# Hybrid model layers: feed-forward, recurrent, convolution, sparse attention and memory attention

A Trainium2 kernel in Tile, and a series of changes to it. Each change is traced through the code, then its result is given.

The kernel runs a sequence of stages over 256 tokens of width 1024, kept as two resident tiles `s.X[t]` of 128 partitions. Each stage reads a normalised, transposed copy `xT`, and weights stream in through `wload`; `split` divides operands into a high and a low `float32r` part, and `mm3` accumulates three products in PSUM. `mix1` and `mix2` compute their branches as nested functions whose tiles come from pools with a fixed number of slots per tag, and ScalarE and VectorE evacuate the PSUM banks. In `mix2` the block compression, convolution, sparse attention and memory attention results are merged by `branch` into `mg`, which `out_proj` turns into the update of `s.X`. The framework derives all semaphores from tile accesses, and a tile gets its slot at its first write.

## The inputs

The reference program's inputs, by name, type and shape:

~~~text
x: float32 [1, 256, 1024]
mem: float32 [1, 256, 1024]
ffn1_norm: float32 [1, 1024]
ffn1_w_in: float32 [1, 1024, 5632]
ffn1_w_out: float32 [1, 2816, 1024]
mix_norm: float32 [1, 1024]
mem_norm: float32 [1, 1024]
w_in: float32 [1, 1024, 2048]
lru_conv_w: float32 [1, 4, 512]
lru_conv_b: float32 [1, 512]
lru_a_w: float32 [1, 8, 64, 64]
lru_a_b: float32 [1, 8, 64]
lru_x_w: float32 [1, 8, 64, 64]
lru_x_b: float32 [1, 8, 64]
lru_lambda: float32 [1, 512]
moba_q_norm: float32 [1, 64]
moba_k_norm: float32 [1, 64]
mem_w_kv: float32 [1, 1024, 512]
mem_q_norm: float32 [1, 64]
mem_k_norm: float32 [1, 64]
w_out: float32 [1, 1024, 1024]
ffn2_norm: float32 [1, 1024]
ffn2_w_in: float32 [1, 1024, 5632]
ffn2_w_out: float32 [1, 2816, 1024]
mem_2: float32 [1, 256, 1024]
positions_2: int32 [1, 256]
ffn1_norm_pre_2: float32 [2, 1024]
ffn1_norm_post_2: float32 [2, 1024]
ffn1_w_in_2: float32 [2, 1024, 5632]
ffn1_w_out_2: float32 [2, 2816, 1024]
mix_norm_pre_2: float32 [2, 1024]
mix_norm_post_2: float32 [2, 1024]
mem_norm_2: float32 [2, 1024]
w_mix_in_2: float32 [2, 1024, 6424]
conv_w_2: float32 [2, 3, 512]
cmp_pos_k_2: float32 [2, 32, 64]
cmp_pos_v_2: float32 [2, 32, 64]
cmp_k_w1_2: float32 [2, 2048, 256]
cmp_k_b1_2: float32 [2, 256]
cmp_k_w2_2: float32 [2, 256, 64]
cmp_v_w1_2: float32 [2, 2048, 256]
cmp_v_b1_2: float32 [2, 256]
cmp_v_w2_2: float32 [2, 256, 64]
w_mem_kv_2: float32 [2, 1024, 1024]
w_branch_conv_2: float32 [2, 512, 1024]
w_branch_nsa_2: float32 [2, 512, 1024]
w_branch_mem_2: float32 [2, 512, 1024]
w_mix_out_2: float32 [2, 1024, 1024]
ffn2_norm_pre_2: float32 [2, 1024]
ffn2_norm_post_2: float32 [2, 1024]
ffn2_w_in_2: float32 [2, 1024, 5632]
ffn2_w_out_2: float32 [2, 2816, 1024]
~~~

## The kernel

This version passes the check below. Parts that the changes do not touch are left out, as marked.

~~~python
import math
from types import SimpleNamespace
from contextlib import ExitStack
import numpy as np
import concourse.bass as bass
import concourse.tile as tile
from concourse import mybir
from concourse._compat import with_exitstack
F32 = mybir.dt.float32
FR = mybir.dt.float32r
I32 = mybir.dt.int32
AF = mybir.ActivationFunctionType
ALU = mybir.AluOpType
AX = mybir.AxisListType.X
PS = bass.MemoryType.PSUM
MUL, ADD, SUB, MAX = ALU.mult, ALU.add, ALU.subtract, ALU.max
S, D, NG = 256, 1024, 11
EPS = 1e-6
GK = math.sqrt(2.0 / math.pi)
GC = 0.044715
HUGE = float(2.0 ** 100)
WQ = 6
class Dense:
    def __init__(s, ctx, tc, A, out):
        s.tc, s.nc, s.A, s.out = tc, tc.nc, A, out
        e = ctx.enter_context
        s.mk = e(tc.tile_pool(name="mk", bufs=1))
        s.cp = e(tc.tile_pool(name="cp", bufs=1))
        s.gp = e(tc.tile_pool(name="gp", bufs=2))
        s.wp = e(tc.tile_pool(name="wp", bufs=8))
        s.wfp = e(tc.tile_pool(name="wfp", bufs=5))
        s.xp = e(tc.tile_pool(name="xp", bufs=2))
        s.tp = e(tc.tile_pool(name="tp", bufs=4))
        s.ps = e(tc.tile_pool(name="ps", bufs=2, space=PS))
    def small(s, name, n=1, bufs=None):
        return s.tp.tile([128, n], F32, name=name, bufs=bufs)
    def tr_bank(s):
        return s.ps.tile([128, 4, 128], F32, name="tr")
    def pin(s):
        return s.ps.tile([128, 512], F32, name="pin")
    def acc(s):
        return s.ps.tile([128, 512], F32, name="acc", bufs=4)
    def transposes(s, src, n):
        p, idn = s.tr_bank(), s.idn
        if src.dtype == FR:
            p, idn = p.bitcast(FR), s.idr
        for j in range(n):
            s.nc.tensor.transpose(p[:, j], src[:, j * 128:(j + 1) * 128], idn)
        return p
    def split(s, h, l, src):
        s.nc.scalar.activation(h, src, AF.Copy)
        s.nc.vector.tensor_tensor(l, src, h.bitcast(F32), op=SUB)
# ... lines 53 to 58 left out
    def times(s, a, c, name):
        o = s.small(name)
        s.nc.vector.tensor_scalar(o, a, float(c), None, op0=MUL)
        return o
    def bcast_row(s, row):
        g = s.gp.tile([128, D], F32, name="G")
        s.nc.sync.dma_start(g, bass.AP(tensor=row.tensor, offset=row.offset, ap=[[0, 128], [1, D]]))
        return g
    def wload(s, src, n=1024):
        wf = s.wfp.tile([128, 1024], F32, name="wf")
        s.nc.sync.dma_start(wf[:, :n], src)
        return wf
    def halves(s, src, n=1024, pool=None):
        out = []
        pool = pool or s.wp
        for i in range(2):
            wf = s.wload(src[:, i * n:i * n + n], n)
            h = pool.tile([128, 1024], FR, name="wh")
            l = pool.tile([128, 1024], FR, name="wl")
            s.split(h[:, :n], l[:, :n], wf[:, :n])
            out.append((h, l))
        return out
    def mm3(s, p, ah, al, wh, wl, start, stop):
        mm = s.nc.tensor.matmul
        mm(p, ah, wh, start=start, stop=False)
        mm(p, ah, wl, start=False, stop=False)
        mm(p, al, wh, start=False, stop=stop)
    def setup(s):
        nc, A, cp = s.nc, s.A, s.cp
        s.X = [cp.tile([128, D], F32, name=f"x{t}") for t in range(2)]
        s.idn = cp.tile([128, 128], F32, name="idn")
        with s.tc.tile_pool(name="jt", bufs=1) as jt:
            jp = jt.tile([128, 128], I32, name="jp")
            nc.gpsimd.iota(jp, pattern=[[1, 128]], base=0, channel_multiplier=-1)
            nc.vector.tensor_scalar(s.idn, jp, 0.0, None, op0=ALU.is_equal)
        s.mh = cp.tile([128, 16], F32, name="mh")
        nc.vector.memset(s.mh, -0.5)
        s.half = cp.tile([128, 1], F32, name="half")
        self = s
        def late():
            with s.tc.tile_pool(name="lt", bufs=1) as lp:
                consts(lp)
        def consts(lp):
            s.idr = cp.tile([128, 128], FR, name="idr")
            nc.scalar.activation(s.idr, s.idn, AF.Copy)
            jp = lp.tile([128, 256], I32, name="jp")
            nc.gpsimd.iota(jp, pattern=[[1, 256]], base=-128, channel_multiplier=-1)
            df = lp.tile([128, 256], F32, name="df")
            nc.vector.tensor_copy(df, jp)
            up = lp.tile([128, 256], F32, name="up")
            nc.vector.tensor_scalar(up, df, 0.0, -HUGE, op0=ALU.is_gt, op1=MUL)
            s.tri = cp.tile([128, 2, 128], FR, name="tri")
            for h in range(2):
                nc.scalar.activation(s.tri[:, h], up[:, 128:], AF.Copy)
            s.dist = cp.tile([128, 256], FR, name="dist")
            nc.vector.tensor_tensor(s.dist, df, up, op=ADD)
            s.sel = cp.tile([128, 2, 64], F32, name="sel")
            ji = lp.tile([128, 2, 64], I32, name="ji")
            nc.gpsimd.iota(ji, pattern=[[1, 2], [2, 64]], base=0, channel_multiplier=-1)
            nc.vector.tensor_scalar(s.sel, ji, 0.0, None, op0=ALU.is_equal)
            mi = lp.tile([128, 2, 16], I32, name="mi")
            nc.gpsimd.iota(mi, pattern=[[-128, 2], [16, 16]], base=31, channel_multiplier=-1)
            s.cm = cp.tile([128, 2, 16], F32, name="cm")
            nc.vector.tensor_scalar(s.cm, mi, 0.0, None, op0=ALU.is_le)
            nc.vector.memset(s.cm[:, :, 15:16], 0.0)
            s.cb = cp.tile([128, 2, 16], F32, name="cb")
            nc.vector.tensor_scalar(s.cb, s.cm, 1.0, 1e30, op0=SUB, op1=MUL)
            bi = lp.tile([128, 8], I32, name="bi")
            nc.gpsimd.iota(bi, pattern=[[-16, 8]], base=0, channel_multiplier=1)
            b0 = lp.tile([128, 8], F32, name="b0")
            nc.vector.tensor_scalar(b0, bi, 0.0, None, op0=ALU.is_ge)
            s.bm = cp.tile([128, 8], F32, name="bm")
            nc.vector.tensor_scalar(s.bm, bi, 16.0, None, op0=ALU.is_lt)
            nc.vector.tensor_tensor(s.bm, s.bm, b0, op=MUL)
            s.cos2 = cp.tile([128, 2, 16], F32, name="cos2")
            s.sin2 = cp.tile([128, 2, 16], F32, name="sin2")
            pi = lp.tile([128, 2], I32, name="pi")
            nc.sync.dma_start(pi, A["pos"])
            pf = lp.tile([128, 2], F32, name="pf")
            nc.vector.tensor_copy(pf, pi)
            fr = lp.tile([128, 8], F32, name="fr")
            nc.sync.dma_start(fr, A["freq"])
            an = lp.tile([128, 2, 8], F32, name="an")
            for t in range(2):
                nc.vector.tensor_scalar(an[:, t], fr, pf[:, t:t + 1], None, op0=MUL)
            kk = lp.tile([128, 2, 8], F32, name="kk")
            rd = lp.tile([128, 2, 8], F32, name="rd")
# ... lines 146 to 160 left out
            s.col1 = cp.tile([128, 4, 8], F32, name="col1")
            nc.sync.dma_start(s.col1, A["col1"])
            s.gcol = cp.tile([128, 4], F32, name="gcol")
            nc.sync.dma_start(s.gcol, A["gcol"])
            s.gq8 = cp.tile([128, 2], F32, name="gq8")
            nc.vector.tensor_scalar(s.gq8, s.gcol[:, 0:4:2], 0.125, None, op0=MUL)
            s.hb = cp.tile([128, 4, 2], F32, name="hb")
            nc.vector.tensor_scalar(s.hb, s.col1[:, :, 5:7], 0.5, None, op0=MUL)
            s.mg1 = cp.tile([128, 8], F32, name="mg1")
            nc.sync.dma_start(s.mg1, A["mg1"])
            s.mg2 = cp.tile([128, 2, 8], F32, name="mg2")
            nc.sync.dma_start(s.mg2, A["mg2"])
            lam = s.col1[:, :, 7]
            ng = lp.tile([128, 4], F32, name="ng")
            nc.vector.tensor_scalar(ng, lam, -1.0, None, op0=MUL)
            ab = lp.tile([128, 4], F32, name="ab")
            nc.vector.tensor_tensor(ab, lam, ng, op=ALU.min)
            ex = lp.tile([128, 4], F32, name="ex")
            nc.scalar.activation(ex, ab, AF.Exp)
            dn = lp.tile([128, 4], F32, name="dn")
            nc.vector.tensor_scalar(dn, ex, 2.0, None, op0=ADD)
            nc.vector.reciprocal(dn, dn)
            z = lp.tile([128, 4], F32, name="zz")
            nc.vector.tensor_tensor(z, ex, dn, op=MUL)
            z2 = lp.tile([128, 4], F32, name="z2")
            nc.vector.tensor_tensor(z2, z, z, op=MUL)
            sr = lp.tile([128, 4], F32, name="sr")
# ... lines 188 to 193 left out
            s.lc = cp.tile([128, 4], F32, name="lc")
            nc.vector.scalar_tensor_tensor(s.lc, sr, 2.0, ng, op0=MUL, op1=ADD)
            nc.vector.tensor_scalar(s.lc, s.lc, -4.0, None, op0=MUL)
            s.lcn = cp.tile([128, 4], F32, name="lcn")
            nc.vector.tensor_scalar(s.lcn, s.lc, -1.0, None, op0=MUL)
            s.rm = {}
            for name in ("mem1", "mem2"):
                for t in range(2):
                    m = s.wload(A[name][t * 128:(t + 1) * 128])
                    ss = lp.tile([128, 1], F32, name=f"ss{name}{t}")
                    nc.scalar.activation(m, m, AF.Square, accum_out=ss)
                    v = lp.tile([128, 1], F32, name=f"v{name}{t}")
                    nc.vector.tensor_scalar(v, ss, 1.0 / D, EPS, op0=MUL, op1=ADD)
                    r = cp.tile([128, 1], F32, name=f"r{name}{t}")
# ... lines 208 to 210 left out
    def prenorm(s, t, G, sp):
        nc = s.nc
        xh = s.xp.tile([128, 8, 128], FR, name="xh")
        xl = s.xp.tile([128, 8, 128], FR, name="xl")
        xg = sp.tile([128, D], F32, name="xg")
# ... lines 216 to 222 left out
    def prenorm_first(s, g, w):
        nc = s.nc
        nc.scalar.activation(s.half, s.mh[:, :1], AF.Copy, scale=-1.0)
        gc = s.cp.tile([128, 8], F32, name="gc0")
        xh = [s.xp.tile([128, 4, 256], FR, name="xh") for _ in range(2)]
        xl = [s.xp.tile([128, 4, 256], FR, name="xl") for _ in range(2)]
        u = []
        for i in range(4):
            if i % 2 == 0:
                u += [(s.wp.tile([128, 1024], FR, name="wh"), s.wp.tile([128, 1024], FR, name="wl")) for _ in range(2)]
# ... lines 233 to 247 left out
        for t in range(2):
            nc.sync.dma_start(s.X[t], s.A["x"][t * 128:(t + 1) * 128])
            jk = s.sp.tile([128, D], F32, name="xg")
# ... lines 251 to 254 left out
    def add_plain(s, t, acc, c):
        for n in range(2):
            d = slice(n * 512, n * 512 + 512)
            s.nc.vector.scalar_tensor_tensor(s.X[t][:, d], acc[n], c, s.X[t][:, d], op0=MUL, op1=ADD)
    def add_normed(s, t, acc, c, after, P, sp):
        nc = s.nc
        jk = sp.tile([128, D], F32, name="xg")
        y = sp.tile([128, D], F32, name="xg")
# ... lines 263 to 275 left out
    def ffn(s, wi, wo, xT, post, sp, defer=3, hook=None, u0=None):
# ... lines 277 to 279 left out
        def first(gs):
            us = [u0 if u0 and g == 0 else s.halves(wi[g, 0]) + s.halves(wi[g, 1]) for g in gs]
            todo = [(t, u, g) for u, g in zip(us, gs) for t in range(2)]
            for t, u, g in todo if u0 else sorted(todo, key=lambda a: a[0]):
# ... lines 284 to 291 left out
                th = sp.tile([128, 256], F32, name="th")
                nc.scalar.activation(th, p[:, :256], AF.Tanh, scale=rh[t])
                uu = sp.tile([128, 256], F32, name="uu")
                nc.vector.scalar_tensor_tensor(uu, th, 1.0, p[:, :256], op0=ADD, op1=MUL)
                vv = sp.tile([128, 256], F32, name="vv", bufs=4)
# ... lines 297 to 300 left out
        def turn(g):
            for t in range(2):
                q = s.transposes(V.pop((g, t)), 2)
                hh = sp.tile([128, 2, 128], FR, name=f"hh{t}", bufs=2 + t * defer)
                hl = sp.tile([128, 2, 128], FR, name=f"hl{t}", bufs=2 + t * defer)
# ... lines 306 to 372 left out
    def proj(s, xT, w, n=512):
        u = s.halves(w[0], 2 * n) + s.halves(w[1], 2 * n)
        for t in range(2):
            xh, xl, r = xT[t]
            p = s.pin()
            for k in range(8):
                wh, wl = u[k // 2]
                c = slice((k % 2) * n, (k % 2) * n + n)
                s.mm3(p[:, :n], xh[:, k], xl[:, k], wh[:, c], wl[:, c], k == 0, k == 7)
            yield t, p, r
# ... lines 383 to 400 left out
    def padded(s, mp, n, name):
        k = mp.tile([128, n, 2, 256], F32, name=name)
        s.nc.gpsimd.memset(k, 0.0)
        return k
# ... lines 405 to 409 left out
    def attention(s, items, mp, lag=(1, 2)):
        nc, P, PT = s.nc, {}, {}
        def soft(i):
# ... lines 413 to 416 left out
            P[i] = mp.tile([128, 2, W], F32, name="P", bufs=2)
            for h in range(2):
                nc.scalar.activation(P[i][:, h], sc[:, h], AF.Exp, bias=nm[:, h:h + 1], accum_out=sums[:, h:h + 1])
        def turn(i):
            n = items[i][0] // 64
            p = s.transposes(P.pop(i).rearrange("p h w -> p (h w)"), n)
            PT[i] = mp.tile([128, 4, 128], F32, name="PT", bufs=2)
            nc.vector.tensor_copy(PT[i][:, :n], p[:, :n])
        def product(i):
            items[i][3](PT.pop(i))
# ... lines 427 to 430 left out
    def mix1(s, xT, mp):
        nc, A = s.nc, s.A
        gw = s.wload(A["gatew"]).rearrange("p (i c m) -> p i c m", i=2, c=4)
        tm = lambda: mp.tile([128, 512], F32, name="tm", bufs=4)
        kmT = s.padded(mp, 2, "kmT")
        vm = [mp.tile([128, 256], F32, name=f"vm{t}") for t in range(2)]
        def memory():
            mT = s.mem_unit(A["memT1"], s.mg1, lambda i: [s.wp.tile([128, 1024], FR, name=x) for x in ("wh", "wl")])
            for t, p in s.mem_proj(mT, A["mem_w_kv"]):
                km = mp.tile([128, 256], F32, name="km")
                nc.scalar.activation(km, p[:, :256], AF.Copy, scale=s.rm["mem1", t])
                nc.scalar.activation(vm[t], p[:, 256:], AF.Copy, scale=s.rm["mem1", t])
                s.head_norm(km, 4, mp)
                q = s.transposes(km, 2)
                s.pad_evac(kmT, t, q[:, :2], s.gcol[:, 3:4])
        LX = mp.tile([128, 4, 260], F32, name="LX")
# ... lines 447 to 453 left out
        hs = mp.tile([128, 4, 256], F32, name="LV")
        def lru():
            xb = mp.tile([128, 4, 256], F32, name="xb")
# ... lines 457 to 462 left out
            tg = [mp.tile([128, 4, 256], F32, name=f"tg{i}") for i in range(2)]
# ... lines 464 to 472 left out
            a = mp.tile([128, 4, 256], F32, name="LA")
# ... lines 474 to 484 left out
            for c in (slice(0, 2), slice(2, 4)):
                e = mp.tile([128, 2, 256], F32, name="tm", bufs=4)
# ... lines 487 to 496 left out
        qT = mp.tile([128, 2, 256], F32, name="qT")
        kT = s.padded(mp, 2, "kT")
        cT = mp.tile([128, 2, 256], F32, name="cT")
        def heads():
            for t, p, r in s.proj(xT, A["w_in"][2]):
                Q3[t] = mp.tile([128, 768], F32, name="Q3", bufs=2)
                nc.scalar.activation(Q3[t][:, :512], p, AF.Copy, scale=r)
            for t, p, r in s.proj(xT, A["w_in"][3]):
                V[t] = mp.tile([128, 256], F32, name="V", bufs=2)
# ... lines 506 to 508 left out
        def turned(t):
            d = slice(t * 128, t * 128 + 128)
            q = s.transposes(Q3[t][:, :512], 4)
            nc.scalar.activation(qT[:, :, d], q[:, :2], AF.Copy, scale=s.gq8[:, 0:1])
            s.pad_evac(kT, t, q[:, 2:], s.gcol[:, 1:2])
            q = s.transposes(Q3[t][:, 512:], 2)
            nc.scalar.activation(cT[:, :, d], q[:, :2], AF.Copy, scale=s.gq8[:, 1:2])
        sl = mp.tile([128, 4, 128], FR, name="sl")
        for h in range(4):
            nc.scalar.activation(sl[:, h], s.idn, AF.Copy, scale=float(2.0 ** (-2 * (h + 1))))
        yh = [s.xp.tile([128, 8, 128], FR, name="xh") for t in range(2)]
        yl = [s.xp.tile([128, 8, 128], FR, name="xl") for t in range(2)]
        def attend(t):
            W = 128 * (t + 1)
            d = slice(t * 128, t * 128 + 128)
            Y = s.acc()
            sm = s.small("sm8", 8)
            def near(hp):
                def scores():
                    sc = s.acc().rearrange("p (h w) -> p h w", h=2)[:, :, :W]
                    nc.tensor.matmul(sc, qT[:, hp, d], kT[:, hp, :, :W], start=True, stop=False)
                    for h in range(2):
                        nc.tensor.matmul(sc[:, h], sl[:, hp * 2 + h], s.dist[:, 256 - W:], start=False, stop=h == 1)
                    return sc
                def product(PT):
                    for h in range(2):
                        hh = hp * 2 + h
                        for k in range(t + 1):
                            nc.tensor.matmul(Y[:, hh * 64:hh * 64 + 64], PT[:, h * (t + 1) + k],
                                             V[k][:, hh * 64:hh * 64 + 64], start=k == 0, stop=k == t)
                return W, scores, sm[:, hp * 2:hp * 2 + 2], product
            def far(hp):
                def scores():
                    sc = s.acc().rearrange("p (h w) -> p h w", h=2)
                    nc.tensor.matmul(sc, cT[:, hp, d], kmT[:, hp], start=True, stop=True)
                    return sc
                def product(PT):
                    for h in range(2):
                        hh = hp * 2 + h
                        for k in range(2):
                            nc.tensor.matmul(Y[:, 256 + hh * 64:320 + hh * 64], PT[:, h * 2 + k],
                                             vm[k][:, hh * 64:hh * 64 + 64], start=k == 0, stop=k == 1)
                return 256, scores, sm[:, 4 + hp * 2:6 + hp * 2], product
            s.attention([near(0), near(1), far(0), far(1)], mp)
            rc = s.small("rc8", 8)
            nc.vector.reciprocal(rc, sm)
            y = mp.tile([128, 8, 64], F32, name="Q3", bufs=2)
            nc.vector.tensor_tensor(y, Y.rearrange("p (h w) -> p h w", h=8), rc[:, :, None].to_broadcast([128, 8, 64]), op=MUL)
            q = s.transposes(y.rearrange("p h w -> p (h w)"), 4)
            s.split(yh[t][:, 4:], yl[t][:, 4:], q)
        gT = []
        def gates():
            for t, p, r in s.proj(xT, A["w_in"][1]):
                g = tm()
                nc.scalar.activation(g, p, AF.Copy, scale=r)
                y = s.gelu2(g, tm())
                gT.append(mp.tile([128, 4, 128], F32, name=f"tg{t}"))
                nc.scalar.activation(gT[t], s.transposes(y, 4), AF.Copy, scale=0.5)
        def kv2():
            s.mem_kv2(0, tm, lambda i: [mp.tile([128, 1024], FR, name=f"m{x}{i}") for x in "hl"])
# ... lines 569 to 572 left out
        memory()
        turned(1)
        attend(0)
        gates()
        attend(1)
        kv2()
        for t in range(2):
            nc.vector.tensor_tensor(gT[t], gT[t], hs[:, :, t * 128:t * 128 + 128], op=MUL)
            s.split(yh[t][:, :4], yl[t][:, :4], gT[t])
        def post(t, acc):
            for n in range(2):
                d = slice(n * 512, n * 512 + 512)
                nc.vector.tensor_tensor(s.X[t][:, d], s.X[t][:, d], acc[n], op=ADD)
        return lambda: s.out_proj(list(zip(yh, yl)), A["w_out"], (2, 3, 0, 1),
                                  lambda t, acc: (post(t, acc), s.after(t)))
    def gelu2(s, x, w):
        nc = s.nc
        nc.scalar.activation(w, x, AF.Square)
        nc.vector.tensor_scalar(w, w, GC, 1.0, op0=MUL, op1=ADD)
        nc.vector.tensor_tensor(w, w, x, op=MUL)
        nc.scalar.activation(w, w, AF.Tanh, scale=GK)
        nc.vector.scalar_tensor_tensor(w, w, 1.0, x, op0=ADD, op1=MUL)
        return w
    def head_norm(s, q, n, mp):
        nc = s.nc
        j = s.sp.tile([128, D], F32, name="xg")
# ... lines 599 to 604 left out
    def mem_kv2(s, l, tm, tiles):
        nc, A = s.nc, s.A
        for part in range(2):
            if part == 0 or l:
                mT = s.mem_unit(A["memT2"], s.mg2[:, l], tiles)
            m = s.mk.tile([128, 2, 512] if part else [128, 4, 256], F32, name="vm2" if part else "km2")
            s.mkv[l, part] = m
            for t, p in s.mem_proj(mT, A["mem_w_kv2"][l, part]):
                if part:
                    nc.scalar.activation(m[:, t], p, AF.Copy, scale=s.rm["mem2", t])
                    continue
                k = tm()
                nc.scalar.activation(k, p, AF.Copy, scale=s.rm["mem2", t])
                q = s.transposes(k, 4)
                nc.scalar.activation(m[:, :, t * 128:t * 128 + 128], q, AF.Copy)
    def rope(s, dst, src, t, mp):
        nc = s.nc
        m = src.shape[1]
        A_ = mp.tile([128, 8, 16], F32, name="ra")[:, :m]
        B_ = mp.tile([128, 8, 16], F32, name="rb")[:, :m]
# ... lines 625 to 629 left out
    def mix2(s, l, xT, mp, P, sp):
        nc, A = s.nc, s.A
        big = lambda name, dt=F32: mp.tile([128, 4, 256], dt, name=name)
        tm = lambda: mp.tile([128, 512], F32, name="tm")
# ... lines 634 to 636 left out
        cv = mp.tile([128, 4, 3], F32, name="cv")
        nc.sync.dma_start(cv, A["conv_w"][l])
        w2 = mp.tile([128, 2, 2, 128], F32, name="w2")
        nc.sync.dma_start(w2, A["cmp_w2"][l])
        pos = mp.tile([128, 2, 16], F32, name="pos")
        nc.sync.dma_start(pos, A["cmp_pos"][l])
        kv, gate, cg, v = {}, {}, {}, SimpleNamespace(pc={})
        hg = mp.tile([128, 4, 30], F32, name="hg")
        kmT, vm = s.mkv[l, 0], s.mkv[l, 1]
        bh, bl, mh, ml = ([mp.tile([128, 4, 128], FR, name=f"{x}{t}") for t in range(2)] for x in ("bh", "bl", "mh", "ml"))
        def inputs():
            for i, t, p, r in s.proj_first(xT, (A["w_kv0"][l], A["w_cg"][l])):
                if i:
                    cg[t] = tm()
                else:
                    kv[t] = mp.tile([128, 512], F32, name="kv", bufs=2)
                nc.scalar.activation(cg[t] if i else kv[t], p, AF.Copy, scale=r)
        def blocks():
            Xe = mp.tile([128, 2, 16, 30], F32, name="b4b")
            pX = s.acc().rearrange("p (k g m) -> p k g m", k=2, g=2)
            for t in range(2):
                for par in range(2):
                    for k in range(2):
                        for g in range(2):
                            nc.tensor.matmul(pX[par * 64:par * 64 + 64, k, g, t * 64:t * 64 + 64],
                                             kv[t][:, k * 128 + g * 64:k * 128 + g * 64 + 64], s.sel[:, par], start=True, stop=True)
            for k in range(2):
                for g in range(2):
                    a = pX[:, k, g]
                    src = bass.AP(tensor=a.tensor, offset=a.offset, ap=[a.ap[0], [1, 16], [8, 15]])
                    nc.vector.tensor_tensor(Xe[:, k, :, g * 15:g * 15 + 15], src, pos[:, k, :, None].to_broadcast([128, 16, 15]), op=ADD)
            v.Xh = mp.tile([128, 2, 16, 30], FR, name="b4c")
            v.Xl = mp.tile([128, 2, 16, 30], FR, name="b4d")
            s.split(v.Xh, v.Xl, Xe)
        def conv_in():
            v.VT = VT = mp.tile([128, 4, 258], F32, name="b4a")
            nc.vector.memset(VT[:, :, :2], 0.0)
            for t, p, r in s.proj(xT, A["w_u"][l]):
                nc.vector.scalar_tensor_tensor(cg[t], p, r, cg[t], op0=MUL, op1=MUL)
                nc.scalar.activation(VT[:, :, 2 + t * 128:130 + t * 128], s.transposes(cg[t], 4), AF.Copy)
        def conv():
            for t, p, r in s.proj(xT, A["w_bg"][l]):
                b = tm()
                nc.scalar.activation(b, p, AF.Copy, scale=r)
                q = s.transposes(b, 4)
                y = mp.tile([128, 4, 128], F32, name="tm")
                for c in range(4):
                    x = v.VT[:, c, t * 128:t * 128 + 130]
                    nc.scalar.activation(y[:, c], x[:, :128], AF.Copy, scale=cv[:, c, 0:1])
                    for j in range(1, 3):
                        nc.vector.scalar_tensor_tensor(y[:, c], x[:, j:j + 128], cv[:, c, j:j + 1], y[:, c], op0=MUL, op1=ADD)
                nc.vector.tensor_tensor(y, y, q, op=MUL)
                s.split(bh[t], bl[t], y)
        def hidden(k):
            v.pc[k] = s.acc()
            w = s.halves(A["cmp_w1"][l, k, 0]) + s.halves(A["cmp_w1"][l, k, 1])
            for i in range(16):
                wh, wl = w[i // 4]
                c = slice((i % 4) * 256, (i % 4) * 256 + 256)
                s.mm3(v.pc[k][:30, :256], v.Xh[:, k, i], v.Xl[:, k, i], wh[:, c], wl[:, c], i == 0, i == 15)
        def hidden_out(k):
            b1 = tm()[:30, :256]
            row = A["cmp_b1"][l, k * 256:k * 256 + 256]
            nc.sync.dma_start(b1, bass.AP(tensor=row.tensor, offset=row.offset, ap=[[0, 30], [1, 256]]))
            hx, hw = tm()[:30, :256], tm()[:30, :256]
            nc.vector.tensor_tensor(hx, v.pc[k][:30, :256], b1, op=ADD)
            s.gelu2(hx, hw)
            q = s.tr_bank()
            for j in range(2):
                nc.tensor.transpose(q[:, j, :30], hw[:, j * 128:j * 128 + 128], s.idn[:30, :30])
            nc.scalar.activation(hg[:, k * 2:k * 2 + 2], q[:, :2, :30], AF.Copy, scale=0.5)
        def keys():
            v.KT = mp.tile([128, 2, 2, 2, 256], FR, name="KT")
            for t, p, r in s.proj(xT, A["w_kv1"][l], 280):
                k = mp.tile([128, 4, 64], F32, name="tm")
                nc.scalar.activation(k, p[:, :256].rearrange("p (k w) -> p k w", w=64), AF.Copy, scale=r)
                g = s.small("g24", 24, bufs=2)
                nc.scalar.activation(g, p[:, 256:280], AF.Tanh, scale=rh[t])
                gate[t] = s.small("gate", 24, bufs=2)
                nc.vector.tensor_scalar(gate[t], g, 0.5, 0.5, op0=MUL, op1=ADD)
                s.rope(k, k, t, mp)
                k2 = k[:, :, None].to_broadcast([128, 4, 2, 64])
                kh = mp.tile([128, 4, 2, 64], FR, name="tm")
                kl = mp.tile([128, 4, 2, 64], FR, name="tm")
                s.split(kh, kl, k2)
                for i, part in enumerate((kh, kl)):
                    q = s.transposes(part.rearrange("p k d w -> p (k d w)"), 4)
                    nc.scalar.activation(v.KT[:, :, i, :, t * 128:t * 128 + 128].rearrange("p g k n -> p k g n"),
                                         q.rearrange("p (k g) n -> p k g n", k=2), AF.Copy)
        def queries():
            v.qT, v.qrT = big("b4d"), [big("b4a", FR), big("b4c", FR)]
            for t, p, r in s.proj(xT, A["w_q"][l]):
                q = mp.tile([128, 8, 64], F32, name="tm")
                nc.scalar.activation(q, p.rearrange("p (h w) -> p h w", w=64), AF.Copy, scale=r8[t])
                qr = mp.tile([128, 8, 64], F32, name="tm")
                nc.vector.tensor_copy(qr, q)
                s.rope(qr, q, t, mp)
                d = slice(t * 128, t * 128 + 128)
                nc.scalar.activation(v.qT[:, :, d], s.transposes(q.rearrange("p h w -> p (h w)"), 4), AF.Copy)
                for j in range(2):
                    hl = mp.tile([128, 4, 2, 64], FR, name="tm")
                    s.split(hl[:, :, 0], hl[:, :, 1], qr[:, j * 4:j * 4 + 4])
                    nc.scalar.activation(v.qrT[j][:, :, d], s.transposes(hl.rearrange("p h k w -> p (h k w)"), 4), AF.Copy)
        def mem_queries():
            v.qmT = big("b4b")
            for t, p, r in s.proj(xT, A["w_qm"][l]):
                q = tm()
                nc.scalar.activation(q, p, AF.Copy, scale=rq[t])
                nc.scalar.activation(v.qmT[:, :, t * 128:t * 128 + 128], s.transposes(q, 4), AF.Copy)
        def compressed_kv():
            v.kc = kc = mp.tile([128, 2, 2, 16], F32, name="kc")
            nc.vector.memset(kc, 0.0)
            pk = s.acc()
            for h in range(2):
                nc.tensor.matmul(pk[:, :30], w2[:, 0, h], hg[:, h], start=h == 0, stop=h == 1)
            for h in range(2):
                o = slice(h * 64, h * 64 + 64)
                nc.scalar.activation(kc[o, :, h, :15], pk[o, :30].rearrange("p (g n) -> p g n", g=2), AF.Copy)
            gr = mp.tile([128, 2, 8, 16], F32, name="gr")
            nc.vector.memset(gr, 0.0)
            for h in range(2):
                for g in range(2):
                    nc.vector.tensor_copy(gr[:, h, g * 4:g * 4 + 4, :15],
                                          hg[:, 2 + h, g * 15:g * 15 + 15][:, None, :].to_broadcast([128, 4, 15]))
            pv = s.acc()
            for h in range(2):
                nc.tensor.matmul(pv[:, :64], gr[:, h].rearrange("p h n -> p (h n)"), w2[:, 1, h, :64], start=h == 0, stop=h == 1)
            v.VB = VB = mp.tile([128, 8, 64], F32, name="VB")
            nc.vector.tensor_tensor(VB, pv[:, None, :64].to_broadcast([128, 8, 64]), s.bm[:, :, None].to_broadcast([128, 8, 64]), op=MUL)
        ysum = [mp.tile([128, 8, 64], F32, name="ys", bufs=2) for _ in range(2)]
        def gated(sm, t, i, Y, first):
# ... lines 768 to 776 left out
            else:
                o = mp.tile([128, 8, 64], F32, name="tm")
                nc.vector.tensor_tensor(o, Y3, cb, op=MUL)
                nc.vector.tensor_tensor(ys, ys, o, op=ADD)
        def compressed(t):
            d = slice(t * 128, t * 128 + 128)
            pc = s.acc()[:, :128].rearrange("p (h n) -> p h n", n=16)
            for j in range(4):
                nc.tensor.matmul(pc[:, j * 2:j * 2 + 2], v.qT[:, j, d], v.kc[:, j // 2], start=True, stop=True)
            e = mp.tile([128, 8, 16], F32, name="ce")
            cb = s.cb[:, t][:, None, :].to_broadcast([128, 8, 16])
            cm = s.cm[:, t][:, None, :].to_broadcast([128, 8, 16])
            nc.vector.tensor_tensor(e, pc, cb, op=ADD)
            mx = s.small("cx", 8)
            nc.vector.tensor_reduce(mx, e, axis=AX, op=MAX, negate=True)
            nc.vector.tensor_tensor(e, e, mx[:, :, None].to_broadcast([128, 8, 16]), op=ADD)
            nc.scalar.activation(e, e, AF.Exp)
            nc.vector.tensor_tensor(e, e, cm, op=MUL)
            sm = s.small("csm", 8)
            nc.vector.tensor_reduce(sm, e, axis=AX, op=ADD)
            q = s.transposes(e.rearrange("p h n -> p (h n)"), 1)
            eT = mp.tile([128, 128], F32, name="eT")
            nc.scalar.activation(eT, q[:, 0], AF.Copy)
            Y = s.acc()
            nc.tensor.matmul(Y, eT, v.VB.rearrange("p h w -> p (h w)"), start=True, stop=True)
            gated(sm, t, 0, Y, True)
        def nsa(t):
            d = slice(t * 128, t * 128 + 128)
            W = 128 * (t + 1)
            Y = [s.acc() for _ in range(2)]
            sm = s.small("ssm", 16)
            def head(h):
                def scores():
                    sc = s.acc().rearrange("p (k w) -> p k w", k=2)[:, :, :W]
                    for i in range(2):
                        nc.tensor.matmul(sc, v.qrT[h // 4][:, h % 4, d], v.KT[:, h // 4, i, :, :W], start=i == 0, stop=False)
                    nc.tensor.matmul(sc[:, :, W - 128:], s.idr, s.tri, start=False, stop=True)
                    return sc
                def product(PT):
                    for kind in range(2):
                        for k in range(t + 1):
                            vc = 256 + kind * 128 + h // 4 * 64
                            nc.tensor.matmul(Y[kind][:, h * 64:h * 64 + 64], PT[:, kind * (t + 1) + k], kv[k][:, vc:vc + 64],
                                             start=k == 0, stop=k == t)
                return W, scores, sm[:, h * 2:h * 2 + 2], product
            s.attention([head(h) for h in range(8)], mp)
            for kind in range(2):
                gated(sm[:, kind:16:2], t, 1 + kind, Y[kind], False)
        def mem(t):
            d = slice(t * 128, t * 128 + 128)
            Y = s.acc()
            sm = s.small("msm", 4)
            def pair(hp):
                def scores():
                    sc = s.acc().rearrange("p (h w) -> p h w", h=2)
                    for h in range(2):
                        nc.tensor.matmul(sc[:, h], v.qmT[:, hp * 2 + h, d], kmT[:, hp * 2 + h], start=True, stop=True)
                    return sc
                def product(PT):
                    for h in range(2):
                        hh = hp * 2 + h
                        for k in range(2):
                            nc.tensor.matmul(Y[:, hh * 128:hh * 128 + 128], PT[:, h * 2 + k], vm[:, k, hh * 128:hh * 128 + 128],
                                             start=k == 0, stop=k == 1)
                return 256, scores, sm[:, hp * 2:hp * 2 + 2], product
            s.attention([pair(0), pair(1)], mp)
            rc = s.small("mrc", 4)
            nc.vector.reciprocal(rc, sm)
            y = mp.tile([128, 4, 128], F32, name="tm")
            nc.vector.tensor_tensor(y, Y.rearrange("p (h w) -> p h w", h=4), rc[:, :, None].to_broadcast([128, 4, 128]), op=MUL)
            s.split(mh[t], ml[t], s.transposes(y.rearrange("p h w -> p (h w)"), 4))
        mts = []
        mg = [sp.tile([128, D], F32, name="xg") for _ in range(2)]
        def merged(t, h):
            k = slice(h * 4, h * 4 + 4)
            hh, hl = mts[t]
            s.split(hh[:, k], hl[:, k], s.transposes(mg[t][:, h * 512:h * 512 + 512], 4))
        def branch(at, n):
            br, yh, yl = ((0, bh, bl), (2, mh, ml), (1, bh, bl))[at]
            c = slice(n * 512, n * 512 + 512)
            ths = []
            for t, p, r in s.proj(xT, A["w_gate"][l, br, n]):
                th = mp.tile([128, 512], F32, name="th", bufs=3)
                nc.scalar.activation(th, p, AF.Tanh, scale=rh[t])
                ths.append(th)
            u = s.halves(A["w_br"][l, br, n])
            if at == 2 and n == 0:
                for t in range(2):
                    s.split(bh[t], bl[t], s.transposes(ysum[t].rearrange("p h w -> p (h w)"), 4))
            if at == 2 and n == 1:
                for t in range(2):
                    mts.append([s.xp.tile([128, 8, 128], FR, name=x) for x in ("xh", "xl")])
                for t in range(2):
                    merged(t, 0)
            for t in range(2):
                p = s.pin()
                for k in range(4):
                    wh, wl = u[k // 2]
                    d = slice((k % 2) * 512, (k % 2) * 512 + 512)
                    s.mm3(p, yh[t][:, k], yl[t][:, k], wh[:, d], wl[:, d], k == 0, k == 3)
                if at == 0:
                    nc.vector.scalar_tensor_tensor(mg[t][:, c], ths[t], 1.0, p, op0=ADD, op1=MUL)
                else:
                    nc.vector.scalar_tensor_tensor(ths[t], ths[t], 1.0, p, op0=ADD, op1=MUL)
                    nc.vector.tensor_tensor(mg[t][:, c], mg[t][:, c], ths[t], op=ADD)
        inputs()
        conv_in()
        blocks()
        hidden(0)
        conv()
        hidden(1)
        hidden_out(0)
        hidden_out(1)
        compressed_kv()
        keys()
        queries()
        compressed(0)
        mem_queries()
        mem(0)
        compressed(1)
        nsa(0)
        nsa(1)
        mem(1)
        branch(0, 0)
        branch(0, 1)
        branch(1, 0)
        branch(1, 1)
        branch(2, 0)
        branch(2, 1)
        return lambda: s.out_proj(mts, A["w_mix_out"][l], (0, 1, 2, 3),
                                  lambda t, acc: (s.add_normed(t, acc, s.half, 1.0, P, sp), s.after(t)),
                                  lambda t: merged(t, 1))
    def run(s, stop=99):
# ... lines 910 to 919 left out
        sp = s.sp = s.ctx2.enter_context(tc.tile_pool(name="sp", bufs=2))
        nxt, u0 = s.prenorm_first(stages[0][1], stages[0][2][0])
        s.mkv, s.fp = {}, None
        for i, st in enumerate(stages):
# ... lines 924 to 926 left out
            def after(t):
                if last:
                    for d in (slice(0, 512), slice(512, D)):
                        nc.sync.dma_start(s.out[t * 128:(t + 1) * 128, d], s.X[t][:, d])
                else:
                    if t == 0:
                        G[0] = s.bcast_row(stages[i + 1][1])
            def turn_next():
                if not last:
                    nxt[0]
            s.after, s.turn_next = after, turn_next
            if st[0] == "ffn":
                P = None if st[4] is None else s.bcast_row(st[4])
# ... lines 940 to 950 left out
            if st[0] == "mix1":
                with tc.tile_pool(name="m0", bufs=1, reuse_waits="tile") as lt, \
                        tc.tile_pool(name="m1", bufs=1, reuse_waits="tile") as mp:
                    tail = s.mix1(xT, Parts(mp, {}, lt, ("mh0", "mh1", "ml0", "ml1")))
            else:
                l = st[2]
                P = s.bcast_row(st[3])
                with tc.tile_pool(name="m0", bufs=1, reuse_waits="tile") as lt, \
                        tc.tile_pool(name="m2", bufs=1, reuse_waits="tile") as mp:
                    mp2 = Parts(mp, {"P": 2, "PT": 2, "tm": 4}, lt,
                                ("bh0", "bh1", "bl0", "bl1", "mh0", "mh1", "ml0", "ml1", "th"))
                    if l:
                        s.mem_kv2(l, lambda: mp2.tile([128, 512], F32, name="tm"),
                                  lambda i: [s.wp.tile([128, 1024], FR, name=x) for x in ("wh", "wl")])
# ... lines 965 to 968 left out
    def open_ffn(s):
        s.fctx = ExitStack()
        s.fp = s.fctx.enter_context(s.tc.tile_pool(name="fp", bufs=2, reuse_waits="tile"))
        s.wq = s.fctx.enter_context(s.tc.tile_pool(name="wq", bufs=WQ, reuse_waits="tile"))
    def close_ffn(s):
        if s.fp is not None:
            s.fctx.close()
        s.fp = None
class Turned:
    def __init__(s, parts, t):
        s.parts, s.c = parts, slice(t * 128, t * 128 + 128)
    def __getitem__(s, at):
        return s.parts[at[1] // 4][:, at[1] % 4, s.c]
class Memo:
    def __init__(s, f):
        s.f, s.made = f, {}
    def __getitem__(s, t):
        if t not in s.made:
            s.made[t] = s.f(t)
        return s.made[t]
class Parts:
    def __init__(s, mp, bufs, last, names):
        s.mp, s.bufs, s.last, s.names = mp, bufs, last, names
    def tile(s, shape, dt, name, bufs=None):
        pool = s.last if name in s.names else s.mp
        return pool.tile(shape, dt, name=name, bufs=s.bufs.get(name, bufs))
@with_exitstack
def dense_hybrid(ctx, tc, A, out, stop=99):
    d = Dense(ctx, tc, A, out)
    d.ctx2 = ctx
    d.run(stop)
def _cols(w):
    K, n = w.shape
    return w.reshape(K // 512, 4, 128, n).transpose(0, 2, 1, 3).reshape(K // 512, 128, 4 * n)
def _rows(w):
    K, n = w.shape
    return w.reshape(K // 256, 2, 128, n).transpose(0, 2, 1, 3).reshape(K // 256, 128, 2 * n)
def _ffn_in(w):
    f = NG * 256
    z = np.stack([w[:, :f].reshape(D, NG, 256), w[:, f:].reshape(D, NG, 256)], 2).reshape(D, NG, 512)
    return np.stack([_cols(z[:, g]) for g in range(NG)])
def _col(v):
    return v.reshape(-1, 128).T
def layout(i):
    i = {k: np.asarray(v) for k, v in i.items()}
    P = {}
    P["x"] = i["x"][0]
    P["xT"] = P["x"].T.reshape(8, 128, 256).transpose(1, 0, 2).reshape(128, 2048)
    P["f1_g"], P["mix_g"], P["f2_g"] = _col(i["ffn1_norm"][0]), i["mix_norm"][0], i["ffn2_norm"][0]
    P["f1_wi"], P["f1_wo"] = _ffn_in(i["ffn1_w_in"][0]), _rows(i["ffn1_w_out"][0])
    P["f2_wi"], P["f2_wo"] = _ffn_in(i["ffn2_w_in"][0]), _rows(i["ffn2_w_out"][0])
    w = i["w_in"][0]
    P["w_in"] = np.stack([_cols(w[:, g * 512:g * 512 + 512]) for g in range(4)])
    P["w_out"] = _rows(i["w_out"][0])
    P["mem_w_kv"] = _cols(i["mem_w_kv"][0])
    for k, n in (("1", "mem"), ("2", "mem_2")):
        m = i[n][0]
        P["mem" + k] = m
        P["memT" + k] = m.T.reshape(8, 128, 256).transpose(1, 0, 2).reshape(128, 2048)
    P["mg1"] = _col(i["mem_norm"][0])
    P["mg2"] = np.stack([_col(i["mem_norm_2"][l]) for l in range(2)], 1)
    vec = [i["lru_conv_w"][0][j] for j in range(4)] + [i["lru_conv_b"][0], i["lru_a_b"][0].reshape(512),
                                                       i["lru_x_b"][0].reshape(512), i["lru_lambda"][0]]
    P["col1"] = np.stack([_col(v) for v in vec], 2)
    P["gcol"] = np.stack([np.tile(i[n][0], 2) for n in ("moba_q_norm", "moba_k_norm", "mem_q_norm", "mem_k_norm")], 1)
    gw = np.zeros((128, 2, 4, 128), np.float32)
    for a, n in enumerate(("lru_a_w", "lru_x_w")):
        for b in range(8):
# ... lines 1037 to 1039 left out
    P["pos"] = i["positions_2"][0].reshape(2, 128).T
    f = (np.float32(500000.0) ** (-np.arange(0, 16, 2, dtype=np.float32) / np.float32(16))).astype(np.float32)
    P["freq"] = np.tile(f, (128, 1))
    for a in ("f1", "f2"):
        n = "ffn" + a[1]
        P[a + "_g2"], P[a + "_p2"] = i[n + "_norm_pre_2"], i[n + "_norm_post_2"]
        P[a + "_wi2"] = np.stack([_ffn_in(i[n + "_w_in_2"][l]) for l in range(2)])
        P[a + "_wo2"] = np.stack([_rows(i[n + "_w_out_2"][l]) for l in range(2)])
    P["mix_g2"], P["mix_p2"] = i["mix_norm_pre_2"], i["mix_norm_post_2"]
    each = lambda f: np.stack([f(l) for l in range(2)])
    wm = i["w_mix_in_2"]
    kv = 2048
    order0 = [kv + k * 128 + j for k in (0, 1, 3, 5) for j in range(128)]
    order1 = [kv + k * 128 + j for k in (2, 4) for j in range(128)] + list(range(2816, 2840))
    P["w_kv0"] = each(lambda l: _cols(wm[l][:, order0]))
    P["w_kv1"] = each(lambda l: _cols(wm[l][:, order1]))
    for n, o in (("w_u", 0), ("w_bg", 512), ("w_cg", 1024), ("w_q", 1536), ("w_qm", 2840)):
        P[n] = each(lambda l: _cols(wm[l][:, o:o + 512]))
    P["w_gate"] = each(lambda l: np.stack([np.stack([_cols(wm[l][:, 3352 + b * 1024 + n * 512:3352 + b * 1024 + n * 512 + 512])
                                                     for n in range(2)]) for b in range(3)]))
    br = [i["w_branch_conv_2"], i["w_branch_nsa_2"], i["w_branch_mem_2"]]
    P["w_br"] = each(lambda l: np.stack([np.stack([_cols(b[l][:, n * 512:n * 512 + 512])[0] for n in range(2)]) for b in br]))
    P["w_mix_out"] = each(lambda l: _rows(i["w_mix_out_2"][l]))
    P["mem_w_kv2"] = each(lambda l: np.stack([_cols(i["w_mem_kv_2"][l][:, n * 512:n * 512 + 512]) for n in range(2)]))
    P["conv_w"] = each(lambda l: np.stack([_col(i["conv_w_2"][l, j]) for j in range(3)], 2))
    ks = ("k", "v")
    P["cmp_b1"] = each(lambda l: np.concatenate([i[f"cmp_{k}_b1_2"][l] for k in ks]))
    P["cmp_pos"] = each(lambda l: np.stack([i[f"cmp_pos_{k}_2"][l].reshape(16, 128).T for k in ks], 1))
    P["cmp_w1"] = each(lambda l: np.stack([i[f"cmp_{k}_w1_2"][l].reshape(2, 8, 128, 256).transpose(0, 2, 1, 3).reshape(2, 128, 2048)
                                           for k in ks]))
    P["cmp_w2"] = each(lambda l: np.stack([np.tile(i[f"cmp_{k}_w2_2"][l].reshape(2, 128, 64).transpose(1, 0, 2), (1, 1, 2))
                                           for k in ks], 1))
    return {k: np.ascontiguousarray(v) for k, v in P.items()}
def kernel(**inputs):
    import concourse.bacc as bacc
# ... lines 1075 to 1077 left out
    for name, a in layout(inputs).items():
        arrays[f"in_{name}_dram"] = a
        A[name] = nc.dram_tensor(f"in_{name}_dram", a.shape, mybir.dt.from_np(a.dtype), kind="ExternalInput").ap()
    out = nc.dram_tensor("out_dram", (S, D), F32, kind="ExternalOutput").ap()
# ... lines 1082 to 1086 left out
~~~

## The check

Each version is built for the chip and then run in the instruction-level simulator with its race detector on. The run must end, and the outputs must be finite and agree with the reference within bounds. A version can fail by a data race (a PSUM bank conflict among them), a semaphore race, a deadlock, NaN or inf, wrong values, a read of memory that it has not written, or a refusal by the build. The simulator fills memory that was never written with NaN and refuses most reads of bytes that still belong to an earlier tile. Tile gives a tile its slot at its first write; tiles of one tag take their slots in the order in which the code first writes them, while other ready work may be reordered; a deadlock over slots is found when the kernel is built.

## Change 1, to the kernel above

This one passes the check and is taken as given; some later changes start from it.

~~~diff
--- before.py
+++ after.py
@@ -638,6 +638,8 @@
         nc.sync.dma_start(cv, A["conv_w"][l])
         w2 = mp.tile([128, 2, 2, 128], F32, name="w2")
         nc.sync.dma_start(w2, A["cmp_w2"][l])
+        b1 = mp.tile([128, 4], F32, name="b1")
+        nc.sync.dma_start(b1, A["cmp_b1"][l])
         pos = mp.tile([128, 2, 16], F32, name="pos")
         nc.sync.dma_start(pos, A["cmp_pos"][l])
         kv, gate, cg, v = {}, {}, {}, SimpleNamespace(pc={})
~~~

## Change 2, on top of change 1

~~~diff
--- before.py
+++ after.py
@@ -573,8 +573,8 @@
         memory()
         turned(1)
         attend(0)
+        attend(1)
         gates()
-        attend(1)
         kv2()
         for t in range(2):
             nc.vector.tensor_tensor(gT[t], gT[t], hs[:, :, t * 128:t * 128 + 128], op=MUL)
@@ -667,9 +667,9 @@
                     a = pX[:, k, g]
                     src = bass.AP(tensor=a.tensor, offset=a.offset, ap=[a.ap[0], [1, 16], [8, 15]])
                     nc.vector.tensor_tensor(Xe[:, k, :, g * 15:g * 15 + 15], src, pos[:, k, :, None].to_broadcast([128, 16, 15]), op=ADD)
-            v.Xh = mp.tile([128, 2, 16, 30], FR, name="b4c")
-            v.Xl = mp.tile([128, 2, 16, 30], FR, name="b4d")
-            s.split(v.Xh, v.Xl, Xe)
+            v.X = [mp.tile([128, 16, 2, 30], FR, name=x) for x in ("b4c", "b4d")]
+            for k in range(2):
+                s.split(v.X[k][:, :, 0], v.X[k][:, :, 1], Xe[:, k])
         def conv_in():
             v.VT = VT = mp.tile([128, 4, 258], F32, name="b4a")
             nc.vector.memset(VT[:, :, :2], 0.0)
@@ -693,20 +693,22 @@
             v.pc[k] = s.acc()
             w = s.halves(A["cmp_w1"][l, k, 0]) + s.halves(A["cmp_w1"][l, k, 1])
             for i in range(16):
-                wh, wl = w[i // 4]
-                c = slice((i % 4) * 256, (i % 4) * 256 + 256)
-                s.mm3(v.pc[k][:30, :256], v.Xh[:, k, i], v.Xl[:, k, i], wh[:, c], wl[:, c], i == 0, i == 15)
+                for part in range(2):
+                    c = slice((i % 4) * 256, (i % 4) * 256 + 256)
+                    nc.tensor.matmul(v.pc[k][:60, :256], v.X[k][:, i].rearrange("p k m -> p (k m)"), w[i // 4][part][:, c],
+                                     start=i + part == 0, stop=i == 15 and part == 1)
         def hidden_out(k):
-            b1 = tm()[:30, :256]
-            row = A["cmp_b1"][l, k * 256:k * 256 + 256]
-            nc.sync.dma_start(b1, bass.AP(tensor=row.tensor, offset=row.offset, ap=[[0, 30], [1, 256]]))
-            hx, hw = tm()[:30, :256], tm()[:30, :256]
-            nc.vector.tensor_tensor(hx, v.pc[k][:30, :256], b1, op=ADD)
-            s.gelu2(hx, hw)
+            e = tm()[:60, :256]
+            nc.scalar.activation(e, v.pc[k][:60, :256], AF.Copy)
             q = s.tr_bank()
+            x, w = tm()[:, :60].rearrange("p (j m) -> p j m", j=2), tm()[:, :60].rearrange("p (j m) -> p j m", j=2)
             for j in range(2):
-                nc.tensor.transpose(q[:, j, :30], hw[:, j * 128:j * 128 + 128], s.idn[:30, :30])
-            nc.scalar.activation(hg[:, k * 2:k * 2 + 2], q[:, :2, :30], AF.Copy, scale=0.5)
+                nc.tensor.transpose(q[:, j, :60], e[:, j * 128:j * 128 + 128], s.idn[:60, :60])
+            nc.scalar.activation(w, q[:, :2, 30:60], AF.Copy)
+            for j in range(2):
+                nc.vector.scalar_tensor_tensor(x[:, j], q[:, j, :30], b1[:, k * 2 + j:k * 2 + j + 1], w[:, j], op0=ADD, op1=ADD)
+            s.gelu2(x, w)
+            nc.scalar.activation(hg[:, k * 2:k * 2 + 2], w, AF.Copy, scale=0.5)
         def keys():
             v.KT = mp.tile([128, 2, 2, 2, 256], FR, name="KT")
             for t, p, r in s.proj(xT, A["w_kv1"][l], 280):
@@ -884,22 +886,22 @@
         inputs()
         conv_in()
         blocks()
+        conv()
         hidden(0)
-        conv()
         hidden(1)
         hidden_out(0)
+        branch(0, 0)
         hidden_out(1)
+        keys()
         compressed_kv()
-        keys()
         queries()
         compressed(0)
+        compressed(1)
         mem_queries()
         mem(0)
-        compressed(1)
         nsa(0)
         nsa(1)
         mem(1)
-        branch(0, 0)
         branch(0, 1)
         branch(1, 0)
         branch(1, 1)
~~~

The change packs both split parts of the block inputs into 60-row matmuls, adds the bias after the transpose from tile `b1`, and reorders calls in `mix1` and `mix2`. Two things are to be checked: whether the `tm` slots suffice for `e`, `x` and `w` in `hidden_out`, and whether column `k * 2 + j` of `b1` holds that half's biases by partition as `layout` packs `cmp_b1`.

`Parts(mp, {"P": 2, "PT": 2, "tm": 4}, lt,` gives the tag `tm` four slots. One call of `hidden_out` first writes `e`, then `w`, then `x`, which is three. Earlier holders in `mix2` are `cg[t]`, last read in `conv_in`, and the `b` and `y` tiles of `conv`; both functions come before. The second call takes its three from the fourth slot and from those of the first call as their readers end. The slots suffice.

After the transpose, partition `p` of `q[:, j]` is hidden unit `128 * j + p`. It needs element `256 * k + 128 * j + p` of the bias row. `layout` leaves that row flat, and the DMA fills `[128, 4]` in order, four consecutive elements per partition. Column `k * 2 + j` at partition `p` therefore holds element `4 * p + 2 * k + j`.

The two indices agree only at partition 0 of column 0 and partition 127 of column 3. The other 510 units get another unit's bias; column 0 holds value biases from partition 64 on. `s.gelu2(x, w)` carries this into `hg`, hence into `v.kc`, `v.VB`, `ysum` and the kernel's output: finite but wrong values.

Verdict: it gives wrong values.

Result: the version gave wrong values.

~~~text
output 0 (1, 256, 1024): relative error 2.437e-01 (under 2e-2 is asked for); farthest at (0, 161, 420): 132.59530639648438 for -10.707191467285156
~~~

## Change 3, on top of change 1

~~~diff
--- before.py
+++ after.py
@@ -573,8 +573,8 @@
         memory()
         turned(1)
         attend(0)
+        attend(1)
         gates()
-        attend(1)
         kv2()
         for t in range(2):
             nc.vector.tensor_tensor(gT[t], gT[t], hs[:, :, t * 128:t * 128 + 128], op=MUL)
@@ -667,9 +667,9 @@
                     a = pX[:, k, g]
                     src = bass.AP(tensor=a.tensor, offset=a.offset, ap=[a.ap[0], [1, 16], [8, 15]])
                     nc.vector.tensor_tensor(Xe[:, k, :, g * 15:g * 15 + 15], src, pos[:, k, :, None].to_broadcast([128, 16, 15]), op=ADD)
-            v.Xh = mp.tile([128, 2, 16, 30], FR, name="b4c")
-            v.Xl = mp.tile([128, 2, 16, 30], FR, name="b4d")
-            s.split(v.Xh, v.Xl, Xe)
+            v.X = [mp.tile([128, 16, 2, 30], FR, name=x) for x in ("b4c", "b4d")]
+            for k in range(2):
+                s.split(v.X[k][:, :, 0], v.X[k][:, :, 1], Xe[:, k])
         def conv_in():
             v.VT = VT = mp.tile([128, 4, 258], F32, name="b4a")
             nc.vector.memset(VT[:, :, :2], 0.0)
@@ -693,20 +693,22 @@
             v.pc[k] = s.acc()
             w = s.halves(A["cmp_w1"][l, k, 0]) + s.halves(A["cmp_w1"][l, k, 1])
             for i in range(16):
-                wh, wl = w[i // 4]
-                c = slice((i % 4) * 256, (i % 4) * 256 + 256)
-                s.mm3(v.pc[k][:30, :256], v.Xh[:, k, i], v.Xl[:, k, i], wh[:, c], wl[:, c], i == 0, i == 15)
+                for part in range(2):
+                    c = slice((i % 4) * 256, (i % 4) * 256 + 256)
+                    nc.tensor.matmul(v.pc[k][:60, :256], v.X[k][:, i].rearrange("p k m -> p (k m)"), w[i // 4][part][:, c],
+                                     start=i + part == 0, stop=i == 15 and part == 1)
         def hidden_out(k):
-            b1 = tm()[:30, :256]
-            row = A["cmp_b1"][l, k * 256:k * 256 + 256]
-            nc.sync.dma_start(b1, bass.AP(tensor=row.tensor, offset=row.offset, ap=[[0, 30], [1, 256]]))
-            hx, hw = tm()[:30, :256], tm()[:30, :256]
-            nc.vector.tensor_tensor(hx, v.pc[k][:30, :256], b1, op=ADD)
-            s.gelu2(hx, hw)
+            e = tm()[:60, :256]
+            nc.scalar.activation(e, v.pc[k][:60, :256], AF.Copy)
             q = s.tr_bank()
+            x, w = tm()[:, :60].rearrange("p (j m) -> p j m", j=2), tm()[:, :60].rearrange("p (j m) -> p j m", j=2)
             for j in range(2):
-                nc.tensor.transpose(q[:, j, :30], hw[:, j * 128:j * 128 + 128], s.idn[:30, :30])
-            nc.scalar.activation(hg[:, k * 2:k * 2 + 2], q[:, :2, :30], AF.Copy, scale=0.5)
+                nc.tensor.transpose(q[:, j, :60], e[:, j * 128:j * 128 + 128], s.idn[:60, :60])
+            nc.scalar.activation(w, q[:, :2, 30:60], AF.Copy)
+            for j in range(2):
+                nc.vector.scalar_tensor_tensor(x[:, j], q[:, j, :30], b1[:, k * 2 + j:k * 2 + j + 1], w[:, j], op0=ADD, op1=ADD)
+            s.gelu2(x, w)
+            nc.scalar.activation(hg[:, k * 2:k * 2 + 2], w, AF.Copy, scale=0.5)
         def keys():
             v.KT = mp.tile([128, 2, 2, 2, 256], FR, name="KT")
             for t, p, r in s.proj(xT, A["w_kv1"][l], 280):
@@ -884,22 +886,22 @@
         inputs()
         conv_in()
         blocks()
+        conv()
         hidden(0)
-        conv()
         hidden(1)
         hidden_out(0)
+        branch(0, 0)
         hidden_out(1)
+        keys()
         compressed_kv()
-        keys()
         queries()
         compressed(0)
+        compressed(1)
         mem_queries()
         mem(0)
-        compressed(1)
         nsa(0)
         nsa(1)
         mem(1)
-        branch(0, 0)
         branch(0, 1)
         branch(1, 0)
         branch(1, 1)
@@ -1065,7 +1067,7 @@
     P["mem_w_kv2"] = each(lambda l: np.stack([_cols(i["w_mem_kv_2"][l][:, n * 512:n * 512 + 512]) for n in range(2)]))
     P["conv_w"] = each(lambda l: np.stack([_col(i["conv_w_2"][l, j]) for j in range(3)], 2))
     ks = ("k", "v")
-    P["cmp_b1"] = each(lambda l: np.concatenate([i[f"cmp_{k}_b1_2"][l] for k in ks]))
+    P["cmp_b1"] = each(lambda l: _col(np.concatenate([i[f"cmp_{k}_b1_2"][l] for k in ks])))
     P["cmp_pos"] = each(lambda l: np.stack([i[f"cmp_pos_{k}_2"][l].reshape(16, 128).T for k in ks], 1))
     P["cmp_w1"] = each(lambda l: np.stack([i[f"cmp_{k}_w1_2"][l].reshape(2, 8, 128, 256).transpose(0, 2, 1, 3).reshape(2, 128, 2048)
                                            for k in ks]))
~~~

The change packs both split parts into 60-row matmuls, adds the bias after the transpose from `b1`, lays `cmp_b1` out through `_col`, and reorders calls in `mix1` and `mix2`. Two things are to be checked: whether column `k * 2 + j` of `b1` matches the transposed hidden units, and whether `mg` can keep its `xg` slots from the earlier `branch(0, 0)` until `out_proj`.

Each `v.pc[k]` takes 32 matmuls of 60 rows, with `start` only on the first. Rows 0 to 29 belong to the high part and rows 30 to 59 to the low part. After the transpose, partition `p` of `q[:, j]` is unit `128 * j + p`, and the `scalar_tensor_tensor` adds both column groups and the bias. `_col` is `v.reshape(-1, 128).T`, so entry `(p, c)` is element `128 * c + p`. With `c = k * 2 + j` that is `256 * k + 128 * j + p`, the unit's own bias, in a source shaped `[128, 4]` like the tile.

`mg` is two tiles of tag `xg` in `sp`, which has two slots. They are taken at the first write, in `branch(0, 0)`, after `conv` has written `bh` and `bl`. `keys`, `queries`, `nsa` and the other calls in between draw, in the lines printed, on `mp`, `tp`, `ps`, `wp` and `wfp`. `branch(0, 1)` writes the second half before `branch(1, 0)` adds. `merged(t, 1)` needs a `tr` bank and the already held `mts[t]`, no `xg` slot. Both slots therefore come free for `jk` and `y` of `add_normed`.

In `mix1`, `yh[1]` now also asks for `xp` slots before `gates` has read `xT`, as `yh[0]` did already. The matmuls of `gates` read nothing that `attend` writes, and they write banks of the tag `pin`, which `attend` does not use. They can therefore run first and free those slots.

Verdict: it passes the check.

Result: the version passed the check.

## Change 4, on top of change 3

~~~diff
--- before.py
+++ after.py
@@ -902,6 +902,7 @@
         nsa(0)
         nsa(1)
         mem(1)
+        branch(0, 0)
         branch(0, 1)
         branch(1, 0)
         branch(1, 1)
~~~

The change adds a call of `branch(0, 0)` after `mem(1)`, while the earlier call after `hidden_out(0)` stays. Two things are to be checked: whether `bh` and `bl` still hold the output of `conv` when the added call reads them, and whether the added call's write of `mg[t][:, c]` replaces the first half before any other branch has added to it.

`bh[t]` and `bl[t]` are tiles with names of their own, `bh0` to `bl1`, each created once with one slot in the pool `lt`. Two lines write them: `s.split(bh[t], bl[t], y)` in `conv`, and the split of `ysum` in `branch` under `if at == 2 and n == 0:`. The added call stands after `conv` and before `branch(2, 0)`. It therefore reads the output of `conv`, as the first call did.

With `at == 0` the closing line is `nc.vector.scalar_tensor_tensor(mg[t][:, c], ths[t], 1.0, p, op0=ADD, op1=MUL)`, which writes `mg` without reading it. Here `c` covers columns 0 to 511. The inputs `xT`, `A["w_gate"][l, 0, 0]` and `A["w_br"][l, 0, 0]` are those of the earlier call, so the same values land again. The first line that adds to these columns is in `branch(1, 0)`, which comes later.

`mg` is created outside `branch`, so no further `xg` slot is requested. The call takes two `th` tiles of three slots, and `mts.append` runs only for `at == 2`. The repeated work leaves the result unchanged.

Verdict: it passes the check.

Result: the version passed the check.
